# A change to a kernel

A Trainium2 kernel in raw Bass. Each change is traced through the code before it is run; then its result is given, and at the end why.

## The inputs

From the reference program:

~~~python
D_MODEL = 1024
BATCH = 1
SEQ = 512
DEPTH = 1
DEC_BATCH = 8
DEC_SEQ = 4
PAST_LEN = 2048
PAGE_SIZE = 128
HEAD_DIM = 64
H_SB = 8
H_DIL = 8
D_SB = H_SB * HEAD_DIM
D_DIL = H_DIL * HEAD_DIM
DIL_CONFIGS = ((128, 1), (512, 4), (2048, 16))
DIL_SPAN = 128
WIN_MAX = 2048
Q_BLOCK = 128
ROPE_THETA = 10000.0
SB_BIAS_INIT = -6.0
PEER_HEADS = 8
PEER_NKEYS = 128
PEER_N = PEER_NKEYS * PEER_NKEYS
PEER_DKEY = 256
PEER_TOPK = 16
PEER_TOKEN_BLOCK = 256
DN_ALPHA = (2.0 * DEPTH) ** 0.25
DN_BETA = (8.0 * DEPTH) ** -0.25
LN_EPS = 1e-5
kernel_name = 'hybrid_stickbreak_dilated_peer_step'
_drawn_inputs = setup_inputs
def setup_inputs(seed: int = 0) -> dict:
    key = jax.random.key(seed)
    ks = jax.random.split(key, 20)
    n_pages = PAST_LEN // PAGE_SIZE
    n_used = DEC_BATCH * n_pages
    n_pool = n_used + n_used // 4
    page_table = jax.random.permutation(ks[0], n_pool)[:n_used].reshape(DEC_BATCH, n_pages).astype(jnp.int32)
    n_buf = min(WIN_MAX, PAST_LEN)
    d_in = 3 * D_SB + 3 * D_DIL
    col_scale = jnp.concatenate([jnp.ones((2 * D_SB,)), jnp.full((D_SB,), DN_BETA),
                                 jnp.ones((2 * D_DIL,)), jnp.full((D_DIL,), DN_BETA)])
    w_in = jax.random.normal(ks[1], (D_MODEL, d_in), jnp.float32) * (D_MODEL ** -0.5) * col_scale[None, :]
    w_out = jax.random.normal(ks[2], (D_SB + D_DIL, D_MODEL), jnp.float32) * ((D_SB + D_DIL) ** -0.5) * DN_BETA
    return {
        'x_prompt': jax.random.normal(ks[3], (BATCH, SEQ, D_MODEL), jnp.float32),
        'x_sample': jax.random.normal(ks[4], (DEC_BATCH, DEC_SEQ, D_MODEL), jnp.float32),
        'cache_k_sb': jax.random.normal(ks[5], (n_pool, PAGE_SIZE, H_SB, HEAD_DIM), jnp.float32),
        'cache_v_sb': jax.random.normal(ks[6], (n_pool, PAGE_SIZE, H_SB, HEAD_DIM), jnp.float32) * DN_BETA,
        'page_table': page_table,
        'state_k_win': jax.random.normal(ks[7], (DEC_BATCH, n_buf, H_DIL, HEAD_DIM), jnp.float32),
        'state_v_win': jax.random.normal(ks[8], (DEC_BATCH, n_buf, H_DIL, HEAD_DIM), jnp.float32) * DN_BETA,
        'w_in': w_in,
        'w_out': w_out,
        'sb_logit_bias': SB_BIAS_INIT + 0.1 * jax.random.normal(ks[17], (H_SB,), jnp.float32),
        'ln1_g': 1.0 + 0.02 * jax.random.normal(ks[9], (D_MODEL,), jnp.float32),
        'ln1_b': 0.02 * jax.random.normal(ks[10], (D_MODEL,), jnp.float32),
        'peer_wq': jax.random.normal(ks[11], (D_MODEL, PEER_HEADS * PEER_DKEY), jnp.float32) * (D_MODEL ** -0.5),
        'peer_subkeys': jax.random.normal(ks[12], (2, PEER_NKEYS, PEER_DKEY // 2), jnp.float32) * ((PEER_DKEY // 2) ** -0.5),
        'peer_u': jax.random.normal(ks[13], (PEER_N, D_MODEL), jnp.float32) * (D_MODEL ** -0.5),
        'peer_v': jax.random.normal(ks[14], (PEER_N, D_MODEL), jnp.float32) * DN_BETA,
        'ln2_g': 1.0 + 0.02 * jax.random.normal(ks[15], (D_MODEL,), jnp.float32),
        'ln2_b': 0.02 * jax.random.normal(ks[16], (D_MODEL,), jnp.float32),
    }
def setup_inputs(seed=0):
    import zlib
    import numpy as np
    out = dict(_drawn_inputs(seed))
    spreads = {}
    factors = {'sb_logit_bias': 8.0, 'ln2_g': 2.86, 'ln2_b': 2.857}
    for name, (base, spread) in spreads.items():
        noise = np.random.default_rng([zlib.crc32(name.encode()), seed]).standard_normal(out[name].shape)
        drawn = base * np.exp(spread * noise) if base else spread * noise
        out[name] = jnp.asarray(drawn.astype(out[name].dtype))
    for name, factor in factors.items():
        out[name] = (out[name] * factor).astype(out[name].dtype)
    return out
~~~

## The kernel

This version passes the check below. Parts that the changes do not touch are left out, as marked.

~~~python
from contextlib import ExitStack
import numpy as np
import concourse.bass as bass
from concourse import mybir
F32 = mybir.dt.float32
F32R = mybir.dt.float32r
BF16 = mybir.dt.bfloat16
I32 = mybir.dt.int32
U32 = mybir.dt.uint32
ALU = mybir.AluOpType
ACT = mybir.ActivationFunctionType
AX_X = mybir.AxisListType.X
P = 128
# ... lines 14 to 16 left out
DB, DT = 8, 4
NS = DB * DT
N = SEQ + NS
NT = 5
NP = NT * P
H, HD = 8, 64
DH = H * HD
NPAIR = H // 2
PAGES = 16
N_POOL = 160
# ... lines 27 to 38 left out
SCALE = HD ** -0.5
# ... lines 40 to 42 left out
LOWEST = -3.0e38
# ... lines 44 to 52 left out
NW = NEAR + FAR
K_SLOTS = 8
# ... lines 55 to 64 left out
def constants():
    r = np.arange(P)
    ident = np.eye(P, dtype=np.float32)
    tri = (r[:, None] >= r[None, :]).astype(np.float32)
# ... lines 69 to 74 left out
        for dil in DILS[1:]:
# ... lines 76 to 106 left out
class Steps:
    def __init__(self, eng, sem):
        self.eng, self.sem, self.base, self.n = eng, sem, 0, 0
# ... lines 110 to 112 left out
    def wait(self, back=0):
        self.eng.wait_ge(self.sem, self.base + (self.n - back))
    def link(self, ins):
        self.do(ins)
        self.wait()
# ... lines 118 to 123 left out
def build(nc, x_prompt, x_sample, cache_k_sb, cache_v_sb, page_table, state_k_win, state_v_win,
# ... lines 125 to 128 left out
    with ExitStack() as ctx:
        kept = ctx.enter_context(nc.sbuf_tensor("kept", [P, KEPT], F32))
        pages_sb = ctx.enter_context(nc.sbuf_tensor("pages_sb", [1, DB * PAGES], I32))
        psum = ctx.enter_context(nc.psum_tensor("psum", [P, 8 * BANK], F32))
        gates_dram = nc.dram_tensor("gates_dram", [NCHUNK, P, NK * CHUNK], F32).ap()
        gelu_dram = nc.dram_tensor("gelu_dram", [SETS, P, ND], F32).ap()
        made = {}
# ... lines 136 to 142 stand in the diff
                 "dotted": "x_high", "added": "x_low", "rows_gelu": "proj_ready", "rows_gated": "qk_ready",
                 "u_rows_in_0": "sample_apart", "u_rows_in_1": "sb_logits", "u_rows_in_2": "x_t_ready",
# ... lines 145 to 151 stand in the diff
                made[name] = ctx.enter_context(nc.semaphore(name))
            return made[name]
# ... lines 154 to 170 left out
        def bank(b, n=1):
            return psum[:, b * BANK:(b + n) * BANK]
        x_nat = take(NT * D).rearrange("p (t d) -> p t d", t=NT)
        sq = take(5 * P)
        ident, tri, ones, diag, iota = (sq[:, i * P:(i + 1) * P] for i in range(5))
# ... lines 176 to 180 left out
        v_n = {k: take(NT * DH).rearrange("p (t d) -> p t d", t=NT) for k in ("sb", "dil")}
        q_s = {k: take(H * NS).rearrange("p (h s) -> p h s", h=H) for k in ("sb", "dil")}
        k_s = {k: take(NPAIR * NS).rearrange("p (c s) -> p c s", c=NPAIR) for k in ("sb", "dil")}
# ... lines 184 to 191 left out
        over = sem("stage_over")
        WITHOUT_POOL = (1, 4)
        stage = {}
        def end_stage(eng):
            name = eng.engine
            stage[name] = stage.get(name, 0) + 1
            if eng is nc.gpsimd and stage[name] in WITHOUT_POOL:
                return
            eng.drain().then_inc(over, 1)
            eng.wait_ge(over, 5 * stage[name] - len([n for n in WITHOUT_POOL if n <= stage[name]]))
# ... lines 202 to 210 stand in the diff
        steps = {}
        def own_steps(eng, name):
            if name not in steps:
                steps[name] = Steps(eng, sem(f"{name}_step"))
# ... lines 215 to 226 left out
        GROUPS = ("q_sb", "k_sb", "q_dil", "k_dil", "v_sb", "v_dil")
# ... lines 228 to 235 left out
        def proj_out(c, half, t):
            kind = GROUPS[c].split("_")[1]
# ... lines 238 to 240 left out
        def _(sp):
            sp.dma_start(sq, square).then_inc(sem("square_in"), 16)
            for t in range(4):
                sp.dma_start(x_nat[:, t, :], x_rows[:, t, :]).then_inc(sem(X_IN[t]), 16)
            sp.wait_ge(sem("tail_cleared"), 1)
            sp.dma_start(x_nat[0:NS, 4, :], xs_rows).then_inc(sem("small_in"), 16)
            sp.dma_start(cos_sb, cosine).then_inc(sem("angles_in"), 16)
            sp.dma_start(sin_sb, sine).then_inc(sem("angles_in"), 16)
            sp.dma_start(pages_sb[:, :], page_table.rearrange("b j -> (b j)").rearrange("(o n) -> o n", o=1))\
              .then_inc(sem("pages_in"), 16)
            for g in range(NG_IN):
                for e in range(2):
                    if g >= 1:
                        sp.wait_ge(sem("w_low"), 2 * (g - 1) + e + 1)
                    sp.dma_start(w_sb[e], w_in_g[2 * COLUMN[GROUPS[g // 2]] + g % 2, e]).then_inc(sem(f"w_in_{e}"), 16)
# ... lines 256 to 296 left out
                    pe.wait_ge(sem("proj_copied"), 10 * c + 10)
# ... lines 298 to 316 left out
                            pe.wait_ge(sem("proj_copied"), u - 3)
# ... lines 318 to 330 left out
        def _(act):
# ... lines 332 to 347 left out
            def q_copy(c):
                kind = GROUPS[c].split("_")[1]
# ... lines 350 to 370 left out
                            .then_inc(sem("proj_copied"), 1)
# ... lines 372 to 375 left out
        def _(dve):
# ... lines 377 to 384 left out
            def qk_copy(c):
                kind = GROUPS[c].split("_")[1]
# ... lines 387 to 398 left out
                dve.wait_ge(sem("proj_copied"), 10 * c + 10)
# ... lines 400 to 445 left out
        for engine in programs:
# ... lines 447 to 460 left out
        bias = small[:, 0:8]
# ... lines 462 to 482 left out
        def _(sp):
            sp.dma_start(bias, sb_logit_bias.rearrange("(o h) -> o h", o=1).to_broadcast([P, H]))\
              .then_inc(sem("counts_in"), 16)
            sp.dma_start(counts, count_prompt.rearrange("p (t k) -> p t k", t=4)).then_inc(sem("counts_in"), 16)
            window(sp, 0, 0, kw_first, "kw_in")
        @part("pool")
        def _(pool):
            pool.wait_ge(sem("counts_in"), 2 * 16)
            for n in range(MOVED):
                move_state(pool, n)
            pool.wait_ge(sem("v_sb_out"), 2 * 16)
            pool.wait_ge(sem("v_dil_out"), (1 + DB) * 16)
# ... lines 495 to 515 left out
                last.then_inc(sem("sb_out"), 1)
# ... lines 517 to 536 left out
        def _(act):
# ... lines 538 to 547 left out
                act.wait_ge(sem("sb_out"), h + 1)
# ... lines 549 to 552 left out
            for h in range(H):
# ... lines 554 to 556 left out
                act.activation(sb_z[h % 3], sb_z[h % 3], ACT.Exp).then_inc(sem("sb_weights"), 1)
# ... lines 558 to 561 left out
        def _(dve):
            dve.wait_ge(sem("counts_in"), 2 * 16)
            def logits(h):
                dve.wait_ge(sem("sb_scores"), h + 1)
                if h >= 3:
                    dve.wait_ge(sem("sb_out"), h - 2)
# ... lines 568 to 578 left out
            for h in range(H):
                if h + 1 < H:
                    logits(h + 1)
                dve.wait_ge(sem("sb_sums"), h + 1)
                dve.tensor_tensor(sb_z[h % 3], sb_z[h % 3], bank(3, 3)[:, 0:WIDE], ALU.subtract)\
# ... lines 584 to 589 stand in the diff
        dl_max, dl_neg, dl_sum, dl_inv = ([small[:, 64 + 16 * i + 4 * e:68 + 16 * i + 4 * e] for e in range(2)]
                                          for i in range(4))
        assert place[0] <= WORK + 6 * WIDE
        @part("pe")
        def _(pe):
            def scores(h):
                if h >= 1:
                    pe.wait_ge(sem("dl_logits"), 4 * h)
                else:
                    pe.wait_ge(sem("sb_logits"), H)
                    pe.wait_ge(sem("sb_exponents"), H)
# ... lines 601 to 604 left out
            def weigh(h):
# ... lines 606 to 614 left out
                last.then_inc(sem("dl_out"), 1)
# ... lines 616 to 631 left out
        def _(act):
            def exps(h):
                act.wait_ge(sem("dl_neg"), h + 1)
                for qb in range(KB):
                    a = PT_AT[qb] * P
                    x = dl_p[h % 2][:, a:a + (qb + 1) * P]
                    act.activation(x, x, ACT.Exp, bias=dl_neg[h % 2][:, qb:qb + 1],
                                   accum_out=dl_sum[h % 2][:, qb:qb + 1]).then_inc(sem("dl_exp"), 1)
            exps(0)
            for h in range(H):
                if h + 1 < H:
                    exps(h + 1)
                act.wait_ge(sem("dl_turn"), h + 1)
                if h >= 2:
                    act.wait_ge(sem("dl_out"), h - 1)
                act.activation(dl_t[h % 2], bank(4, 3)[:, 0:WIDE], ACT.Copy).then_inc(sem("dl_turned"), 1)
        @part("dve")
        def _(dve):
            dve.wait_ge(sem("counts_in"), 2 * 16)
            def logits(h):
# ... lines 652 to 655 left out
                    dve.wait_ge(sem("sb_out"), H - 1 + h)
                for qb in range(KB):
                    a, w = PT_AT[qb] * P, (qb + 1) * P
                    dve.tensor_tensor_reduce(out=dl_p[h % 2][:, a:a + w], in0=bank(qb)[:, 0:w], in1=counts[:, qb, 0:w],
                                             scale=SCALE, scalar=LOWEST, op0=ALU.add, op1=ALU.max,
                                             accum_out=dl_max[h % 2][:, qb:qb + 1]).then_inc(sem("dl_logits"), 1)
                dve.wait_ge(sem("dl_logits"), 4 * h + 4)
                dve.tensor_scalar(dl_neg[h % 2], dl_max[h % 2], -1.0, None, ALU.mult).then_inc(sem("dl_neg"), 1)
            def scale(h):
                dve.wait_ge(sem("dl_inverse"), h + 1)
                dve.wait_ge(sem("dl_out"), h + 1)
# ... lines 667 to 671 left out
            for h in range(H):
# ... lines 673 to 677 left out
                dve.reciprocal(dl_inv[h % 2], dl_sum[h % 2]).then_inc(sem("dl_inverse"), 1)
# ... lines 679 to 682 left out
        def _(pe):
            pe.wait_ge(sem("dl_out_scaled"), H)
            for t in range(4):
                for half in range(2):
                    u = 2 * t + half
                    if u >= 4:
                        pe.wait_ge(sem("o_t_copied"), u - 3)
                    for c in range(4):
                        last = pe.transpose(bank(u % 4)[:, c * P:(c + 1) * P],
                                            o_nat[:, t, (4 * half + c) * P:(4 * half + c + 1) * P], ident)
                    last.then_inc(sem("o_t_ready"), 1)
        @part("act")
        def _(act):
            act.wait_ge(sem("k_dil_out"), (1 + DB) * 16)
            for u in range(8):
                t, half = u // 2, u % 2
                act.wait_ge(sem("o_t_ready"), u + 1)
                act.activation(o_t[:, 4 * half:4 * half + 4, t * P:(t + 1) * P],
# ... lines 701 to 707 stand in the diff
        def to_rows(a):
            return a.rearrange("(o d) -> o d", o=1).to_broadcast([P, D])
        def norm_first(dve, st, x, g, count, r=P):
            for half in range(2):
                st.do(dve.bn_stats(stats[0:r, half, :], x[:, half * 512:(half + 1) * 512]))
            st.wait()
# ... lines 714 to 716 left out
        def norm_second(dve, st, x, b, count, r=P):
            dve.wait_ge(sem("deviation"), count)
            st.link(dve.reciprocal(inverse[0:r], deviation[0:r]))
            dve.scalar_tensor_tensor(x, x, inverse[0:r], b[0:r], ALU.mult, ALU.add).then_inc(sem("normed"), 1)
        def layer_norm(dve, st, x, g, b, count, r=P):
            norm_first(dve, st, x, g, count, r)
            norm_second(dve, st, x, b, count, r)
        HT = H * DT
        SW = PAGES * HT
# ... lines 726 to 737 stand in the diff
        ss_z = take(SW + HT)
        new_z, new_p = (take(DB * HT) for _ in range(2))
        new_e = ss_e[:, 0:DB * HT]
        QUAD = 4
        QUADS = PAGES // QUAD
        k_turned = [take(QUAD * DH).rearrange("p (c n) -> p c n", c=NPAIR) for _ in range(2)]
        q_page = take(HT)
        quad_rows = take(QUAD * P)
        page_logits = take(SW)
        mask_sb = page_logits[:, 0:DB * HT]
# ... lines 748 to 752 left out
        dw_rows = take(P)
        window_sb = take(WK)
        fresh_sb = take(DB * NS)
# ... lines 756 to 758 left out
        wo_sb = wo_tensor[:, :].rearrange("p (k n) -> p k n", k=KD)
        kw = work_era.enter_context(nc.sbuf_tensor("state_keys", [P, NW * DH], F32))[:, :].rearrange("p (m c) -> p m c", m=NW)
# ... lines 761 to 768 stand in the diff
        def pair_rows(pair):
            return slice(pair * 32, pair * 32 + PH_ROWS)
        def pair_heads(pair):
# ... lines 772 to 777 stand in the diff
        def more(b):
            return not (isinstance(b, int) and b >= DB - 1)
# ... lines 780 to 783 left out
        def _(sp):
            sp.dma_start(mask_sb[0:NS, :], mask_new).then_inc(sem("masks_in"), 16)
            sp.dma_start(window_sb, count_window).then_inc(sem("masks_in"), 16)
            sp.dma_start(fresh_sb, count_fresh).then_inc(sem("masks_in"), 16)
            for to, frm in ((row_g1, ln1_g), (row_b1, ln1_b)):
                sp.dma_start(to, to_rows(frm)).then_inc(sem("norms_in"), 16)
            def window_keys(b):
                sp.wait_ge(sem("kw_turned"), b + 1)
                window(sp, b, 0, kw, "kw_in")
            def window_values(b):
                sp.wait_ge(sem("dw_out"), b + 1)
# ... lines 795 to 804 stand in the diff
                        keys(b, K_SLOTS + s)
                    if s >= PAGES - K_SLOTS and pages and not (isinstance(b, int) and b == DB - 1):
                        keys(b + 1, s - (PAGES - K_SLOTS))
                    if s == 1 and more(b):
                        window_keys(b + 1)
                    if s == ROWS_AT and more(b):
# ... lines 811 to 825 stand in the diff
            pe.drain().then_inc(sem("quad_scored"), 2)
            pe.drain().then_inc(sem("quad_turned"), 1)
            pe.drain().then_inc(sem("values_used"), V_SLOTS)
            pe.drain().then_inc(sem("seq_out"), 1)
# ... lines 830 to 843 stand in the diff
                for pair in range(NPAIR):
                    last = pe.transpose(bank(j % 2)[:, pair * P:(pair + 1) * P],
                                        k_page[j % K_SLOTS][:, pair * P:(pair + 1) * P], ident)
# ... lines 847 to 861 left out
            def sums(b):
# ... lines 863 to 865 left out
                pe.matmul(bank(4), lhsT=ones, rhs=ss_c[:, HT:SW + HT], start=False, stop=True).then_inc(sem("seq_sums"), 1)
            def weigh(b, j):
# ... lines 868 to 873 left out
                for pair in range(NPAIR):
                    last = pe.matmul(bank(5)[pair_rows(pair), 0:P], lhsT=z_pages[:, j, pair_heads(pair)],
                                     rhs=v[:, pair_dims(pair)], start=(j == 0), stop=(j == PAGES))
                last.then_inc(sem("values_used" if j < PAGES else "seq_out"), 1)
            def turn_out(b):
                pe.wait_ge(sem("seq_rows"), b + 2)
                pe.wait_ge(sem("seq_stored"), 2 * b + 1)
                pe.wait_ge(sem("dw_stored"), 2 * min(b + 2, DB) + 1)
                pe.transpose(bank(4)[:, 0:P], pv_rows, ident).then_inc(sem("seq_turned"), 1)
# ... lines 883 to 893 stand in the diff
                    if 2 <= b <= 5:
# ... lines 895 to 906 left out
            def turn_weights(b):
                pe.wait_ge(sem("dw_scaled"), b + 1)
                for m in range(NW + 1):
                    w = P if m < NW else NS
                    last = pe.transpose(bank(6, 2)[0:w, m * P:(m + 1) * P], dw_p[:, m * P:m * P + w], ident)
                last.then_inc(sem("dw_turn"), 1)
# ... lines 913 to 919 stand in the diff
                        last = pe.matmul(bank(3)[pair_rows(pair), 0:P], lhsT=dw_t[:, m, pair_heads(pair)],
                                         rhs=v[:, pair_dims(pair)], start=(m == 0), stop=(m == NW))
# ... lines 922 to 936 stand in the diff
                    pe.wait_ge(sem("dw_turned"), t + 3)
# ... lines 938 to 942 left out
            def turn(b, pages, before):
                for s in range(PAGES):
                    if pages:
# ... lines 946 to 950 left out
                        if s == 0:
# ... lines 952 to 957 stand in the diff
                            weigh_window(b, ((0, 1, 2), (3, 4, 5), (6, 7))[s - OUT_W_AT])
# ... lines 959 to 979 left out
        def _(pool):
            def values(b, j):
                g = PAGES * b + j
                page = pool.value_load(pages_sb[0:1, g:g + 1], min_val=0, max_val=N_POOL - 1)
# ... lines 984 to 986 left out
            pool.wait_ge(sem("pages_in"), 16)
            for b in range(DB + 1):
                if b < DB:
# ... lines 990 to 993 left out
                    pool.tensor_copy(q_page.rearrange("p (h t) -> p h t", h=H), q_s["sb"][:, :, b * DT:(b + 1) * DT])\
# ... lines 995 to 998 left out
        @part("act")
# ... lines 1000 to 1009 stand in the diff
                if m < NW - 1:
# ... lines 1011 to 1022 stand in the diff
                act.activation(deviation, mean_var[:, 1:2], ACT.Sqrt, bias=eps).then_inc(sem("deviation"), 1)
            def quad_copy(b, g):
                act.wait_ge(sem("quad_scored"), QUADS * b + g + 3)
                act.wait_ge(sem("quad_turned"), QUADS * b + g + 1)
                act.activation(quad_rows, bank(2), ACT.Copy).then_inc(sem("quad_copied"), 1)
            def turn(b, pages, before):
                for s in range(PAGES):
                    if pages:
                        if s % QUAD == 0:
                            act.wait_ge(sem("quad_scored"), QUADS * b + s // QUAD + 1)
                        act.wait_ge(sem("page_turned"), PAGES * b + s + 1 + K_SLOTS)
                        act.activation(k_turned[s // QUAD % 2][:, :, s % QUAD * P:(s % QUAD + 1) * P], bank(s % 2).rearrange("p (c n) -> p c n", c=NPAIR), ACT.Copy)\
# ... lines 1035 to 1040 stand in the diff
                        if s >= KEYS_AT and (s - KEYS_AT) % 2 == 0 and more(b):
                            key_copy(b + 1, s - KEYS_AT)
# ... lines 1043 to 1046 left out
                    if s == 0:
# ... lines 1048 to 1050 left out
                        act.activation(ss_e, ss_e, ACT.Ln, bias=1.0).then_inc(sem("seq_log"), 1)
                    if s == EXP_AT:
                        act.wait_ge(sem("seq_exponents"), b)
                        act.activation(ss_z[:, 0:SW], ss_z[:, 0:SW], ACT.Exp).then_inc(sem("weights_ready"), 1)
# ... lines 1055 to 1058 left out
        def _(dve):
            st = own_steps(dve, "dve")
            dve.memset(eps, EPS).then_inc(sem("eps_set"), 1)
            dve.memset(bank(5)[:, 0:P], 0.0).then_inc(sem("banks_cleared"), 1)
            dve.memset(bank(6, 2), 0.0).then_inc(sem("banks_cleared"), 1)
            dve.memset(bank(2), 0.0).then_inc(sem("banks_cleared"), 1)
            st.link(dve.tensor_copy(bias_ht, bias.rearrange("p (h o) -> p h o", o=1).to_broadcast([P, H, DT])))
            st.do(dve.memset(new_z, 0.0))
            st.do(dve.memset(new_p, 0.0))
            flat_bias = small[:, 8:40]
# ... lines 1069 to 1084 stand in the diff
            dve.drain().then_inc(sem("seq_stored"), 1)
            dve.drain().then_inc(sem("dw_turned"), 1)
            dve.drain().then_inc(sem("dw_stored"), 1)
            dve.drain().then_inc(sem("dw_rows"), 1)
            def window_logits(b):
# ... lines 1090 to 1092 left out
                dve.tensor_tensor_reduce(out=dw_p[:, 0:WK], in0=bank(6, 2)[:, 0:WK], in1=window_sb,
                                         scale=SCALE, scalar=LOWEST, op0=ALU.add, op1=ALU.max, accum_out=dw_max)\
                    .then_inc(sem("dw_logits"), 1)
                st.wait()
# ... lines 1097 to 1101 left out
                dve.tensor_scalar(dw_top, dw_top, -1.0, None, ALU.mult).then_inc(sem("dw_top"), 1)
            def normalise(b):
# ... lines 1104 to 1106 left out
                dve.tensor_scalar(dw_p, dw_p, dw_inv, None, ALU.mult).then_inc(sem("dw_scaled"), 1)
# ... lines 1108 to 1111 left out
            def window_rows(b):
                dve.wait_ge(sem("dw_out"), b + 2)
                dve.tensor_copy(dw_rows, bank(3)[:, 0:P]).then_inc(sem("dw_rows"), 1)
            def window_store(b):
                dve.wait_ge(sem("dw_rows_turned"), b + 1)
                out = bank(4)[:, 0:P].rearrange("p (c n) -> p c n", c=NPAIR)
                for e in range(2):
                    r = slice(64 * e, 64 * e + 64)
                    dve.tensor_scalar(o_t[r, 4:8, bass.ds(b * DT + SEQ, DT)], out[r, :, e * DT:(e + 1) * DT],
                                      1.0, None, ALU.mult).then_inc(sem("dw_stored"), 1)
            def keep_quad(b, g):
# ... lines 1123 to 1125 left out
                dve.tensor_copy(page_logits[:, g * QUAD * HT:(g + 1) * QUAD * HT].rearrange("p (j c n) -> p j c n", j=QUAD, c=NPAIR),
                                bank(2).rearrange("p (j c n) -> p j c n", j=QUAD, c=NPAIR)[:, :, :, 0:PH_ROWS])\
# ... lines 1128 to 1133 stand in the diff
                                         ALU.mult, ALU.add).then_inc(sem("seq_logits"), 1)
                dve.tensor_scalar(ss_z[:, SW:SW + HT], by_b(new_z)[:, bass.ds(b, 1), :].rearrange("p o n -> p (o n)"),
# ... lines 1136 to 1149 stand in the diff
                    .then_inc(sem("residual"), 1)
            def window_step(b, s):
# ... lines 1152 to 1160 left out
                    window_store(b)
                if s > KEYS_AT and (s - KEYS_AT) % 2 == 1 and more(b):
# ... lines 1163 to 1168 stand in the diff
                        page_step(b, s)
                    if pages and s not in (TOP_AT, NORM_AT, KEYS_AT):
# ... lines 1171 to 1182 left out
            def page_step(b, s):
                if True:
                    if s == 0:
# ... lines 1186 to 1192 left out
                        for step in (2, 4, 8, 16):
                            w = SW + HT - step * HT
                            ins = dve.tensor_tensor(ss_c[:, 0:w], ss_c[:, 0:w], ss_c[:, step * HT:SW + HT], ALU.add)
# ... lines 1196 to 1202 left out
            def close(b, pages, before):
# ... lines 1204 to 1209 left out
                if before:
                    dve.wait_ge(sem("seq_turned"), b)
                    out = bank(4)[:, 0:P].rearrange("p (c n) -> p c n", c=NPAIR)
                    for e in range(2):
                        r = slice(64 * e, 64 * e + 64)
                        dve.tensor_scalar(o_t[r, 0:4, bass.ds((b - 1) * DT + SEQ, DT)], out[r, :, e * DT:(e + 1) * DT],
                                          1.0, None, ALU.mult).then_inc(sem("seq_stored"), 1)
            over_sequences(turn)
        for engine in programs:
# ... lines 1219 to 1233 left out
        def _(sp):
            for to, frm in ((row_g, ln1_g), (row_b, ln1_b)):
                sp.dma_start(to, to_rows(frm)).then_inc(sem("norms_in"), 16)
            sp.dma_start(keys_n, peer_subkeys.rearrange("c k d -> k c d")).then_inc(sem("small_in"), 16)
            for g in range(2):
                sp.dma_start(wq_sb[g], wq_g[g]).then_inc(sem(f"w_in_{g}"), 16)
        @part("pool")
        def _(pool):
            for n in range(MOVED, 2 * DB):
                for piece in range(PIECES):
                    move_state(pool, n, piece, PIECES)
        @part("pe")
        def _(pe):
            def turn(t):
                pe.wait_ge(sem("normed"), t + 1)
                for half in range(2):
                    u = 2 * t + half
                    if u >= 4:
                        pe.wait_ge(sem("h1_low"), u - 3)
                    for k in range(4):
                        last = pe.transpose(bank(4 + u % 4)[:, k * P:(k + 1) * P],
                                            x_nat[:, t, (4 * half + k) * P:(4 * half + k + 1) * P], ident)
                    last.then_inc(sem("h1_t_ready"), 1)
            for k in range(KD):
                for j in range(4):
                    last = pe.matmul(bank(0)[j * NS:(j + 1) * NS, 0:D // 4], lhsT=o_t[:, k, SEQ:N],
                                     rhs=wo_sb[:, k, j * (D // 4):(j + 1) * (D // 4)], start=(k == 0), stop=(k == KD - 1))
            last.then_inc(sem("mixed"), 1)
            for t in range(NT):
                turn(t)
        @part("act")
        def _(act):
            for t in range(NT):
                if t == 1:
                    act.wait_ge(sem("variance"), NT)
                    act.activation(deviation[0:NS], mean_var[0:NS, 1:2], ACT.Sqrt, bias=eps[0:NS]).then_inc(sem("deviation"), 1)
                for half in range(2):
                    u = 2 * t + half
                    act.wait_ge(sem("h1_t_ready"), u + 1)
                    if t < NTD:
                        act.activation(h1_f[:, 4 * half:4 * half + 4, t * P:(t + 1) * P],
                                       bank(4 + u % 4).rearrange("p (k n) -> p k n", k=4), ACT.Copy)
                    act.activation(h1_tile(0, slice(4 * half, 4 * half + 4), t),
                                   bank(4 + u % 4).rearrange("p (k n) -> p k n", k=4), ACT.Copy).then_inc(sem("h1_high"), 1)
# ... lines 1278 to 1300 left out
        for engine in programs:
# ... lines 1302 to 1326 left out
        def top16(dve, st, values, rest, out, index, n, chunk=None):
# ... lines 1328 to 1350 left out
        def _(sp):
            for g in range(2, NWQ):
                sp.wait_ge(sem("w_low"), 2 * NG_IN + g - 1)
                sp.dma_start(wq_sb[g % 2], wq_g[g]).then_inc(sem(f"w_in_{g % 2}"), 16)
# ... lines 1355 to 1545 left out
            def turn(t):
                pass
# ... lines 1548 to 1567 left out
        def _(pool):
            pool.wait_ge(sem("ijg_ready"), NT)
            for p in range(2):
                pool.indirect_dma_start(out=first_rows[p], out_offset=None, in_=peer_u,
                                        in_offset=bass.IndirectOffsetOnAxis(ap=idx_t[:, p:p + 1], axis=0))\
                    .then_inc(sem(f"u_rows_in_{p}"), 16)
# ... lines 1574 to 1606 left out
            def turn(t):
                pe.wait_ge(sem("ijg_ready"), t + 3)
                if t >= 2:
                    pe.wait_ge(sem("table_copied"), 4 * TILE_CHUNKS * (t - 1) + 3)
                for x in range(3):
                    last = pe.transpose(bank(0)[:, x * P:(x + 1) * P], ijg[:, x, :], ident)
                last.then_inc(sem("ijg_turn"), 1)
# ... lines 1614 to 1685 left out
            def turn(t):
                act.wait_ge(sem("ijg_turn"), t + 1)
                act.activation(ijg_t[:, :, t * P:(t + 1) * P], bank(0)[:, 0:3 * P].rearrange("p (x n) -> p x n", x=3), ACT.Copy)\
                    .then_inc(sem("ijg_turned"), 1)
# ... lines 1690 to 1905 left out
        def _(dve):
# ... lines 1907 to 1944 left out
            def add(q, p):
# ... lines 1946 to 2001 left out
        def _(act):
            for i, t in enumerate(LAST_ORDER):
                r = rows_of(t)
                act.wait_ge(sem("variance"), NT + i + 1)
                act.activation(deviation[0:r], mean_var[0:r, 1:2], ACT.Sqrt, bias=eps[0:r]).then_inc(sem("deviation"), 1)
        @part("dve")
        def _(dve):
            st = own_steps(dve, "dve")
            dve.wait_ge(sem("norms_in"), 6 * 16)
            dve.wait_ge(sem("added"), PLACES * SETS)
            for i, t in enumerate(LAST_ORDER):
                r = rows_of(t)
                if t == NT - 1:
                    dve.wait_ge(sem("f_turned"), 1)
                if t < NTD:
                    dve.wait_ge(sem("y_tile"), t + 1)
                f = y_t if t == NTD else bank(2 * t if t < NTD else 6, 2)[0:r]
                dve.scalar_tensor_tensor(x_nat[0:r, t, :], x_nat[0:r, t, :], ALPHA, f, ALU.mult, ALU.add).then_inc(sem("residual"), 1)
                dve.wait_ge(sem("residual"), NT + 3 + i + 1)
                layer_norm(dve, st, x_nat[0:r, t, :], row_g2, row_b2, NT + i + 1, r)
        @part("sp")
        def _(sp):
            for i, t in enumerate(LAST_ORDER):
                sp.wait_ge(sem("normed"), NT + i + 1)
                to = y_rows[t] if t < 4 else y_sample.rearrange("b t d -> (b t) d")
                sp.dma_start(to, x_nat[0:rows_of(t), t, :]).then_inc(sem("y_out"), 16)
        @part("sp")
        def _(sp):
            sp.wait_ge(sem("y_out"), NT * 16)
            sp.wait_ge(sem("window_moved"), (MOVED + (2 * DB - MOVED) * PIECES) * 16)
# ... lines 2032 to 2036 left out
        def _(eng):
            run(programs["sp"], eng)
        @block.tensor
        def _(eng):
            run(programs["pe"], eng)
        @block.scalar
        def _(eng):
            run(programs["act"], eng)
        @block.vector
        def _(eng):
            run(programs["dve"], eng)
        @block.gpsimd
        def _(eng):
            run(programs["pool"], eng)
# ... lines 2051 to 2055 left out
def kernel(**inputs):
# ... lines 2057 to 2063 left out
    for name, a in given.items():
        arrays[f"in_{name}_dram"] = a
        args.append(nc.dram_tensor(f"in_{name}_dram", a.shape, mybir.dt.from_np(a.dtype), kind="ExternalInput").ap())
    for i, shape in enumerate(_OUTS):
        args.append(nc.dram_tensor(f"out_{i}_dram", shape, F32, kind="ExternalOutput").ap())
# ... lines 2069 to 2071 left out
~~~

## The check

Each version is built for the chip and then run in the instruction-level simulator with its race detector on. The run must end, and the outputs must be finite and agree with the reference within bounds. A version can fail by a data race, a semaphore race, a deadlock, NaN or inf, wrong values, a read of memory that it has not written, or a refusal by the build. The simulator fills memory that was never written with NaN and refuses most reads of bytes that still belong to an earlier tile.

## Change 1, to the kernel above

~~~diff
--- before.py
+++ after.py
@@ -136,7 +136,6 @@
         AGAIN = {"early_in_0": "dl_out_scaled", "early_in_1": "dl_scores", "early_turned": "dl_turn",
                  "early_copied": "dl_turned", "early_hidden": "o_t_copied", "early_gelu": "o_t_ready",
                  "early_out_0": "x_prompt_in", "early_out_1": "counts_in",
-                 "dw_rows": "dl_neg", "dw_rows_turned": "dl_inverse", "vw_in": "dl_out",
                  "sample_scores": "tail_cleared", "sample_rows_in": "square_in",
                  "pick_made": "proj_copied", "best_less": "sb_scores", "gate_exp": "sb_weights",
                  "ijg_ready": "qk_copied_dve", "ijg_turn": "q_copied_act", "ijg_turned": "staged_cleared",
@@ -145,7 +144,7 @@
                  "u_rows_in_3": "angles_in", "u_rows_in_4": "roped", "v_rows_in_0": "sb_exponents",
                  "v_rows_in_1": "sb_log", "v_rows_in_2": "sb_out", "v_rows_in_3": "sb_out_copied",
                  "v_rows_in_4": "sb_softplus", "gates_in_0": "sb_sums", "gates_in_1": "dl_exp"}
-        ON_FROM = {"kw_in": ("x_in_1", 16)}
+        ON_FROM = {"kw_in": ("x_in_1", 16), "vw_in": ("x_in_2", 16), "dw_rows": ("x_in_3", 16)}
         def sem(name):
             name = AGAIN.get(name, ON_FROM.get(name, (name, 0))[0])
             if name not in made:
@@ -202,9 +201,6 @@
         def clear_semaphores(sp):
             for name in AGAIN.values():
                 sp.sem_clear(sem(name))
-            sp.drain().then_inc(sem("cleared"), 1)
-        def await_cleared(eng):
-            eng.wait_ge(sem("cleared"), 1)
         programs = {"sp": [], "pe": [], "act": [], "dve": [], "pool": []}
         def part(engine):
             return programs[engine].append
@@ -584,6 +580,23 @@
                     .then_inc(sem("sb_exponents"), 1)
                 if h + 1 < H:
                     softplus(h + 1)
+        k_page = [v_n[kind][:, t, :] for kind in ("sb", "dil") for t in range(K_SLOTS // 2)]
+        cache_k = cache_k_sb.rearrange("g p h d -> g p (h d)")
+        def key_page(sp, g):
+            page = sp.value_load(pages_sb[0:1, g:g + 1], min_val=0, max_val=N_POOL - 1)
+            sp.dma_start(k_page[g % K_SLOTS], cache_k[bass.ds(page, 1)].rearrange("o p c -> (o p) c"))\
+                .then_inc(sem(f"k_page_{g % K_SLOTS}"), 16)
+        @part("sp")
+        def _(sp):
+            sp.wait_ge(sem("pages_in"), 16)
+            sp.wait_ge(sem("sb_out"), H)
+            sp.wait_ge(sem("v_sb_out"), 2 * 16)
+            for j in range(K_SLOTS // 2):
+                key_page(sp, j)
+            sp.wait_ge(sem("dl_out"), H)
+            sp.wait_ge(sem("v_dil_out"), (1 + DB) * 16)
+            for j in range(K_SLOTS // 2, K_SLOTS):
+                key_page(sp, j)
         PT_AT = (0, 1, 3, 6)
         dl_p = [take(WIDE, WORK)] + [take(WIDE)]
         dl_t = [take(WIDE) for _ in range(2)]
@@ -701,7 +714,6 @@
                                bank(u % 4).rearrange("p (c n) -> p c n", c=4), ACT.Copy).then_inc(sem("o_t_copied"), 1)
         for engine in programs:
             programs[engine].append(end_stage)
-            programs[engine].append(clear_semaphores if engine == "sp" else await_cleared)
         stats = small[:, 64:76].rearrange("p (g s) -> p g s", g=2)
         mean_var, deviation, inverse = small[:, 80:82], small[:, 84:85], small[:, 88:89]
         eps = small[:, 92:93]
@@ -726,12 +738,12 @@
         SUMS_AT, EXP_AT, PV_AT = 4, 5, 6
         TOP_AT, EXP_W_AT, NORM_AT, TURN_W_AT, OUT_W_AT = 2, 3, 4, 5, 6
         KEYS_AT, ROWS_AT, STORE_AT = 9, 10, 11
+        NEW_LOG_AT, NEW_SOFTPLUS_AT, NEW_SUMS_AT, NEW_EXP_AT, NEW_WEIGHTS_AT = 1, 3, 4, 6, 7
         WK = NW * P
         V_SLOTS = 8
         PH_ROWS = 2 * DT
         work_era.close()
         take_in(work_era, "sample", ALL_COLUMNS - SAMPLE - KD * D - NW * DH)
-        k_page = [v_n[kind][:, t, :] for kind in ("sb", "dil") for t in range(K_SLOTS // 2)]
         v_page = [take(DH) for _ in range(V_SLOTS)]
         ss_e = take(SW)
         ss_p, ss_c = take(SW + HT), take(SW + HT)
@@ -761,8 +773,8 @@
         kw_t = take(NW * DH).rearrange("p (c n) -> p c n", c=NPAIR)
         row_g1, row_b1 = take(D), take(D)
         MIX_AT, NORM_1_AT, DEVIATION_AT, NORM_2_AT = 7, 11, 12, 13
+        new_bank = bank(5)[:, P:P + DB * HT]
         z_pages = ss_z.rearrange("p (j n) -> p j n", j=PAGES + 1)
-        cache_k = cache_k_sb.rearrange("g p h d -> g p (h d)")
         cache_v = cache_v_sb.rearrange("g p h d -> g p (h d)")
         def by_b(a):
             return a.rearrange("p (b n) -> p b n", b=DB)
@@ -772,6 +784,8 @@
             return slice(pair * PH_ROWS, (pair + 1) * PH_ROWS)
         def pair_dims(pair):
             return slice(pair * P, (pair + 1) * P)
+        def key_bank(b, m):
+            return bank(3 + m % 2 if b == 0 else 3)
         def over_sequences(turn):
             for b in range(DB + 1):
                 turn(b, b < DB, b >= 1)
@@ -795,10 +809,8 @@
                 window(sp, b, 1, vw, "vw_in")
             def keys(b, j):
                 g = PAGES * b + j
-                page = sp.value_load(pages_sb[0:1, bass.ds(g, 1)], min_val=0, max_val=N_POOL - 1)
                 sp.wait_ge(sem("page_turned"), g + 1)
-                sp.dma_start(k_page[j % K_SLOTS], cache_k[bass.ds(page, 1)].rearrange("o p c -> (o p) c"))\
-                    .then_inc(sem(f"k_page_{j % K_SLOTS}"), 16)
+                key_page(sp, g)
             def turn(b, pages):
                 for s in range(PAGES):
                     if s < PAGES - K_SLOTS and pages:
@@ -811,15 +823,10 @@
                         window_values(b + 1)
                     if isinstance(b, int) and b == 0 and s < KD:
                         sp.dma_start(wo_sb[:, s, :], w_out[s * P:(s + 1) * P, :]).then_inc(sem("w_out_in"), 16)
-            sp.wait_ge(sem("pages_in"), 16)
-            for j in range(K_SLOTS):
-                keys(0, j)
             window_values(0)
-            turn(0, True)
-            with sp.Fori(0, DB - 2) as i:
-                turn(i + 1, True)
-            turn(DB - 1, True)
-            turn(DB, False)
+            for b in range(DB + 1):
+                turn(b, b < DB)
+            clear_semaphores(sp)
         @part("pe")
         def _(pe):
             pe.drain().then_inc(sem("page_turned"), K_SLOTS)
@@ -830,14 +837,6 @@
             pe.drain().then_inc(sem("kw_turned"), 1)
             pe.drain().then_inc(sem("dw_out"), 1)
             pe.drain().then_inc(sem("dw_scores"), 1)
-            pe.wait_ge(sem("banks_cleared"), 3)
-            out = by_b(bank(6)[0:NS, 0:DB * HT])
-            for pair in range(NPAIR):
-                last = pe.matmul(out[:, :, pair * 8:(pair + 1) * 8].rearrange("p b (e t) -> p b e t", e=2),
-                                 lhsT=k_s["sb"][:, pair, :],
-                                 rhs=q_s["sb"][:, 2 * pair:2 * pair + 2, :].rearrange("p e (b t) -> p b e t", t=DT),
-                                 start=True, stop=True)
-            last.then_inc(sem("new_scores"), 1)
             def turn_page(b, j):
                 pe.wait_ge(sem(f"k_page_{j % K_SLOTS}"), 32 * b + 16 * (j // K_SLOTS) + 16)
                 pe.wait_ge(sem("page_copied"), PAGES * b + j + 1)
@@ -883,11 +882,13 @@
             def turn_keys(b, m):
                 if m == 0:
                     pe.wait_ge(sem("kw_in"), ON_FROM["kw_in"][1] + 64 * b + 64)
-                    pe.wait_ge(sem("dw_rows"), b + 1)
-                else:
+                    pe.wait_ge(sem("dw_rows"), ON_FROM["dw_rows"][1] + b + 1)
+                elif b == 0 and m >= 2:
+                    pe.wait_ge(sem(f"kw_copied_{m % 2}"), m // 2)
+                elif b >= 1:
                     pe.wait_ge(sem(f"kw_copied_{(m - 1) % 2}"), (4 - (m - 1) % 2) * b + (m - 1) // 2 + 1)
                 for pair in range(NPAIR):
-                    last = pe.transpose(bank(3)[:, pair * P:(pair + 1) * P], kw[:, m, pair * P:(pair + 1) * P], ident)
+                    last = pe.transpose(key_bank(b, m)[:, pair * P:(pair + 1) * P], kw[:, m, pair * P:(pair + 1) * P], ident)
                 last.then_inc(sem("kw_turned" if m == NW - 1 else "kw_turn"), 1)
             def window_scores(b, ranges):
                 if ranges[0][0] == 0:
@@ -913,7 +914,7 @@
             def weigh_window(b, ms):
                 if ms[0] == 0:
                     pe.wait_ge(sem("dw_turned"), b + 2)
-                    pe.wait_ge(sem("vw_in"), 64 * b + 64)
+                    pe.wait_ge(sem("vw_in"), ON_FROM["vw_in"][1] + 64 * b + 64)
                 for m in ms:
                     v = vw[:, m, :] if m < NW else v_n["dil"][:, 4, :]
                     for pair in range(NPAIR):
@@ -922,15 +923,23 @@
                 if ms[-1] == NW:
                     last.then_inc(sem("dw_out"), 1)
             def turn_rows(b):
-                pe.wait_ge(sem("dw_rows"), b + 2)
+                pe.wait_ge(sem("dw_rows"), ON_FROM["dw_rows"][1] + b + 2)
                 if not (isinstance(b, int) and b == 0):
                     pe.wait_ge(sem("seq_exponents"), b)
                 pe.transpose(bank(4)[:, 0:P], dw_rows, ident).then_inc(sem("dw_rows_turned"), 1)
             for m in range(NW):
                 turn_keys(0, m)
-            pe.wait_ge(sem("new_softplus"), 1)
-            pe.matmul(bank(7)[:, 0:DB * HT], lhsT=tri, rhs=new_p, start=True, stop=True).then_inc(sem("new_sums"), 1)
-            pe.wait_ge(sem("new_exponents"), 1)
+            out = by_b(new_bank[0:NS, :])
+            for pair in range(NPAIR):
+                last = pe.matmul(out[:, :, pair * 8:(pair + 1) * 8].rearrange("p b (e t) -> p b e t", e=2),
+                                 lhsT=k_s["sb"][:, pair, :],
+                                 rhs=q_s["sb"][:, 2 * pair:2 * pair + 2, :].rearrange("p e (b t) -> p b e t", t=DT),
+                                 start=True, stop=True)
+            last.then_inc(sem("new_scores"), 1)
+            pe.wait_ge(sem("banks_cleared"), 3)
+            def new_sums():
+                pe.wait_ge(sem("new_softplus"), 1)
+                pe.matmul(new_bank, lhsT=tri, rhs=new_p, start=True, stop=True).then_inc(sem("new_sums"), 1)
             def mix(t, k):
                 if k == 0:
                     pe.wait_ge(sem("w_out_in"), KD * 16)
@@ -952,6 +961,8 @@
                             window_scores(b, ((0, BANK),))
                         if s == 1:
                             window_scores(b, ((BANK, WK - BANK), (WK, NS)))
+                        if b == 0 and s == NEW_SUMS_AT:
+                            new_sums()
                         if s == TURN_W_AT:
                             turn_weights(b)
                         if OUT_W_AT <= s < OUT_W_AT + 3:
@@ -1000,10 +1011,14 @@
         def _(act):
             st = own_steps(act, "act")
             act.drain().then_inc(sem("page_copied"), 2)
-            act.wait_ge(sem("new_logits"), 1)
-            st.link(act.activation(new_e[0:NS], new_z[0:NS], ACT.Abs))
-            st.link(act.activation(new_e[0:NS], new_e[0:NS], ACT.Exp, scale=-1.0))
-            act.activation(new_e[0:NS], new_e[0:NS], ACT.Ln, bias=1.0).then_inc(sem("new_log"), 1)
+            def new_log():
+                act.wait_ge(sem("new_logits"), 1)
+                st.link(act.activation(new_e[0:NS], new_z[0:NS], ACT.Abs))
+                st.link(act.activation(new_e[0:NS], new_e[0:NS], ACT.Exp, scale=-1.0))
+                act.activation(new_e[0:NS], new_e[0:NS], ACT.Ln, bias=1.0).then_inc(sem("new_log"), 1)
+            def new_weights():
+                act.wait_ge(sem("new_exponents"), 1)
+                act.activation(new_z[0:NS], new_z[0:NS], ACT.Exp).then_inc(sem("new_weights"), 1)
             def key_copy(b, m):
                 if m == 0:
                     act.wait_ge(sem("dw_scores"), b + 1)
@@ -1011,12 +1026,10 @@
                     act.wait_ge(sem("kw_turn"), (NW - 1) * b + m + 1)
                 else:
                     act.wait_ge(sem("kw_turned"), b + 2)
-                act.activation(kw_t[:, :, m * P:(m + 1) * P], bank(3).rearrange("p (c n) -> p c n", c=NPAIR), ACT.Copy)\
+                act.activation(kw_t[:, :, m * P:(m + 1) * P], key_bank(b, m).rearrange("p (c n) -> p c n", c=NPAIR), ACT.Copy)\
                     .then_inc(sem("kw_copied_0"), 1)
             for m in range(0, NW, 2):
                 key_copy(0, m)
-            act.wait_ge(sem("new_exponents"), 1)
-            act.activation(new_z[0:NS], new_z[0:NS], ACT.Exp).then_inc(sem("new_weights"), 1)
             act.wait_ge(sem("eps_set"), 1)
             def deviate(t):
                 act.wait_ge(sem("variance"), t + 1)
@@ -1035,6 +1048,10 @@
                             .then_inc(sem("page_copied"), 1)
                         if s >= QUAD and s % QUAD == 0:
                             quad_copy(b, s // QUAD - 1)
+                        if b == 0 and s == NEW_LOG_AT:
+                            new_log()
+                        if b == 0 and s == NEW_WEIGHTS_AT:
+                            new_weights()
                         if s == EXP_W_AT:
                             act.wait_ge(sem("dw_top"), b + 1)
                             act.activation(dw_p, dw_p, ACT.Exp, bias=dw_top, accum_out=dw_sum).then_inc(sem("dw_exp"), 1)
@@ -1069,16 +1086,6 @@
             st.do(dve.memset(dw_t, 0.0))
             turned = bank(6, 2).rearrange("p (m c n) -> p m c n", m=NW + 1, c=NPAIR)
             weights = dw_t.rearrange("p m (c n) -> p m c n", c=NPAIR)
-            dve.wait_ge(sem("masks_in"), 3 * 16)
-            st.wait()
-            st.link(dve.tensor_tensor(by_b(mask_sb)[0:NS], by_b(mask_sb)[0:NS],
-                                      flat_bias[0:NS].rearrange("p (o n) -> p o n", o=1).to_broadcast([NS, DB, HT]), ALU.add))
-            dve.wait_ge(sem("new_scores"), 1)
-            dve.scalar_tensor_tensor(new_z[0:NS], bank(6)[0:NS, 0:DB * HT], SCALE, mask_sb[0:NS], ALU.mult, ALU.add)\
-                .then_inc(sem("new_logits"), 1)
-            dve.wait_ge(sem("new_log"), 1)
-            dve.scalar_tensor_tensor(new_p[0:NS], new_z[0:NS], 0.0, new_e[0:NS], ALU.max, ALU.add)\
-                .then_inc(sem("new_softplus"), 1)
             dve.drain().then_inc(sem("seq_logits"), 1)
             dve.drain().then_inc(sem("quad_kept"), 1)
             dve.drain().then_inc(sem("seq_rows"), 1)
@@ -1128,6 +1135,8 @@
                     .then_inc(sem("quad_kept"), 1)
             def logits(b):
                 dve.wait_ge(sem("quad_kept"), QUADS * b + QUADS + 1)
+                if b == 0:
+                    dve.wait_ge(sem("new_weights"), 1)
                 dve.scalar_tensor_tensor(ss_z[:, 0:SW].rearrange("p (j n) -> p j n", j=PAGES),
                                          page_logits.rearrange("p (j n) -> p j n", j=PAGES), SCALE,
                                          flat_bias.rearrange("p (o n) -> p o n", o=1).to_broadcast([P, PAGES, HT]),
@@ -1136,14 +1145,24 @@
                                   1.0, None, ALU.mult).then_inc(sem("seq_logits"), 1)
             def key_copy(b, m):
                 dve.wait_ge(sem("kw_turn"), (NW - 1) * b + m + 1)
-                dve.tensor_copy(kw_t[:, :, m * P:(m + 1) * P], bank(3).rearrange("p (c n) -> p c n", c=NPAIR))\
+                dve.tensor_copy(kw_t[:, :, m * P:(m + 1) * P], key_bank(b, m).rearrange("p (c n) -> p c n", c=NPAIR))\
                     .then_inc(sem("kw_copied_1"), 1)
             for m in range(1, NW, 2):
                 key_copy(0, m)
-            dve.wait_ge(sem("new_sums"), 1)
-            dve.tensor_tensor(new_z[0:NS], new_z[0:NS], bank(7)[0:NS, 0:DB * HT], ALU.subtract)\
-                .then_inc(sem("new_exponents"), 1)
-            dve.wait_ge(sem("new_weights"), 1)
+            dve.wait_ge(sem("masks_in"), 3 * 16)
+            st.wait()
+            st.link(dve.tensor_tensor(by_b(mask_sb)[0:NS], by_b(mask_sb)[0:NS],
+                                      flat_bias[0:NS].rearrange("p (o n) -> p o n", o=1).to_broadcast([NS, DB, HT]), ALU.add))
+            dve.wait_ge(sem("new_scores"), 1)
+            dve.scalar_tensor_tensor(new_z[0:NS], new_bank[0:NS], SCALE, mask_sb[0:NS], ALU.mult, ALU.add)\
+                .then_inc(sem("new_logits"), 1)
+            def new_softplus():
+                dve.wait_ge(sem("new_log"), 1)
+                dve.scalar_tensor_tensor(new_p[0:NS], new_z[0:NS], 0.0, new_e[0:NS], ALU.max, ALU.add)\
+                    .then_inc(sem("new_softplus"), 1)
+            def new_exponents():
+                dve.wait_ge(sem("new_sums"), 1)
+                dve.tensor_tensor(new_z[0:NS], new_z[0:NS], new_bank[0:NS], ALU.subtract).then_inc(sem("new_exponents"), 1)
             def residual(t):
                 dve.wait_ge(sem("mixed"), t + 1)
                 dve.scalar_tensor_tensor(x_nat[:, t, :], x_nat[:, t, :], ALPHA, bank(6, 2), ALU.mult, ALU.add)\
@@ -1163,6 +1182,10 @@
                     key_copy(b + 1, s - KEYS_AT)
             def turn(b, pages, before):
                 for s in range(PAGES):
+                    if b == 0 and s == NEW_SOFTPLUS_AT:
+                        new_softplus()
+                    if b == 0 and s == NEW_EXP_AT:
+                        new_exponents()
                     if pages and s in (TOP_AT, NORM_AT, KEYS_AT):
                         window_step(b, s)
                     if before:
~~~

### Trace

1. Hunks in diff order.
 - `AGAIN` loses `dw_rows`, `dw_rows_turned` and `vw_in`. `ON_FROM` puts `vw_in` on `x_in_2` and `dw_rows` on `x_in_3`, both from 16.
 - The `cleared` handshake is deleted.
 - SP gets a stage-2 part that loads key pages 0 to 7 into `k_page`, which is tiles 0 to 3 of `v_n`.
 - The clear leaves the start of the sample stage.
 - New step constants, `new_bank` (bank 5, columns 128 to 383) and `key_bank` (bank 3 or 4 for b = 0) appear.
 - SP: `keys` calls `key_page`, the loop is unrolled, and the clear runs last.
 - PE: new-token scores move after the key transposes, `turn_keys` gets new waits, and `new_sums` moves to step 4.
 - ACT: `new_log` goes to step 1 and `new_weights` to step 7.
 - DVE: masks and `new_logits` follow the key copies, `new_softplus` goes to step 3, `new_exponents` to step 6, and `logits(0)` waits for `new_weights`.

2. Can a clear wipe a semaphore still in use? SP runs `clear_semaphores(sp)` after its sample loop, while the other engines are still in that stage. The cleared names (`sb_out`, `dl_scores`, `counts_in` and so on) are waited on in stages 1 and 2. The stage-2 `end_stage` takes a drain and an increment of `over` from all five engines, since `WITHOUT_POOL = (1, 4)` omits Pool only at stages 1 and 4. All those waits therefore precede the clear.

3. Are new names of cleared semaphores used in the sample stage? The printed sample code uses only `dw_rows`, `dw_rows_turned` and `vw_in` of the old keys, and exactly those left `AGAIN`. The new part waits on `dl_out`, which is no longer a value to be cleared. The other keys serve later work. The stage-3 `eng.drain().then_inc(over, 1)` on SP follows the clear, so later users are ordered after it.

4. Rebased counts. `x_in_t` gets 16 from the x load. For b = 0, `vw_in` is waited to 16 + 64, for b = 7 to 16 + 512. `dw_rows` is 17 after DVE's drain, matching `turn_keys(0, 0)`. After `window_rows(0)` it is 18, matching `turn_rows(0)` (16 + 0 + 2) and `turn_keys(1, 0)` (16 + 1 + 1). The `X_IN` definition is left out; `ON_FROM["kw_in"]` already relied on `x_in_1` at 16. `dw_rows_turned` starts at zero under its own name, and its wait is `b + 1`. One semaphore is added and `cleared` is gone, so the total is level.

5. Early key pages: do the loads overwrite live V? Pages 0 to 3 land on `v_n["sb"]` tiles 0 to 3. SP first waits for `sb_out` at H, the last stick-breaking PE read, and for `v_sb_out` at 32, the stores. Pages 4 to 7 wait for `dl_out` at H and `v_dil_out` at 9·16. Tile 4 is not in `k_page`, so `v_n["dil"][:, 4, :]` survives. `pages_in` is waited for before `value_load`. No overlap remains.

6. Could SP's long waits stall stage 2? The only printed stage-2 SP part issues bias, counts and window loads before the new part, so dilated attention does not need SP afterwards. The issuer of the V stores is left out; Pool already waits for both counts in this stage.

7. Page counting. `k_page_s` is 16 after the early load, and PE's `turn_page(0, j)` needs 16 for j < 8. `keys(0, 8)` waits for `page_turned` at 9, which is 8 from the drain plus page 0 transposed. It reloads slot 0 to 32, and PE page 8 needs 32. For b = 1, page 0 needs 48, which is its third load. At b = 7 the guard stops the next sequence. Since 16b is a multiple of 8, `g % K_SLOTS` is `j % K_SLOTS`. Pool's `values` already makes static `value_load` calls, so the unrolled form has a counterpart.

8. Key transposes for b = 0, NW = 7. m = 0 writes bank 3, m = 1 bank 4 with no wait. m = 2 waits for `kw_copied_0` at 1, the ACT copy of m = 0 from bank 3. m = 3 waits for `kw_copied_1` at 1, DVE's copy of m = 1. m = 4, 5 and 6 need 2, 2 and 3, each the previous occupant of that bank. For b = 1, m = 1 waits for `kw_copied_0` at 5, after four even copies of b = 0. Could bank 4 be in other use at the start? DVE's memsets touch banks 2, 5, 6 and 7 only. Its next writer `turn_rows(0)` needs `dw_rows` at 18, which DVE reaches after `key_copy(0, 5)`.

9. Does the score matmul into bank 5 collide with `dve.memset(bank(5)[:, 0:P], 0.0)`? The PE wait for `banks_cleared` now comes after the scores. The Trainium skill's PSUM page says that two engines on one bank and quadrant collide even at disjoint columns. However, PE's `turn_keys(0, 0)` comes first and waits for `dw_rows` at 17. That increment sits on `dve.drain()`, issued after all three memsets, and a drain waits until the engine is idle. The memset is finished.

10. Bits and later writers in bank 5. The four score matmuls have `start=True` at disjoint columns; a later one clears bits but not data, as the PSUM page states, and none accumulates. `new_sums` overwrites all 128 partitions of columns 128 to 383 after `new_softplus`, which DVE issues after reading the scores. Page-value accumulation in columns 0 to 127 starts for sequence 0 in turn 1, so no group is open. `weigh` then follows `logits(0)`, which comes after `new_exponents` has read the bank. The deleted PE wait for `new_exponents` is covered for bank 5, and banks 6 and 7 no longer hold these sums.

11. Data of the new-token chain. DVE's `new_logits` waits for masks and `new_scores`; `keep_quad` overwrites `mask_sb` at step 6, after DVE's step-3 wait for `new_log`, which ACT signals only after its wait for `new_logits`. ACT writes `new_e` (in `ss_e`) at step 1 with links between operations; DVE reads it at step 3 after `new_log`. ACT next uses `ss_e` in turn 1, after `logits(0)`. `new_exponents` rewrites `new_z` after ACT's final logarithm, and ACT exponentiates after that. `logits(0)` waits for `new_weights`, so all copies from `new_z` are final. Rows 32 to 127 of `new_z` and `new_p` are zeroed earlier; `st.wait()` precedes the logits.

12. Can the new steps cycle? DVE step 3 waits for ACT step 1, which waits for `new_logits` before the turns and early page transposes. PE step 4 waits for DVE step 3. DVE step 6 waits for PE step 4, ACT step 7 waits for DVE step 6, and DVE's close waits for ACT step 7. Window dependencies fit: ACT step 3 needs DVE step 2, which needs PE step 1; PE step 5 needs DVE step 4, which needs ACT step 3. ACT's step-4 quad copy needs PE's scoring of pages 0 to 3, whose copies are issued by ACT step 3. Every printed edge goes to an earlier point. Some quad placement lines are left out.

13. No printed fault remains. The riskiest access is the score matmul into bank 5 ahead of `banks_cleared`, closed by the `dw_rows` wait on DVE's drain. The other exposed one is the early load over `v_n`, closed by `sb_out`, `dl_out` and the store waits. The residual risk is in hidden uses of reused semaphore names. The forecast is a pass.

Verdict before the run: it passes the check (chance of passing: 80 in 100).

### Result

The version passed the check. It also gave the right result on a Trainium2 chip.

## Why change 1 passed

A near version failed with a data race:

~~~text
RaceCondition: Single-core race (core 0)
WRITE(attention) without proper synchronization with prior op READ(attention) that updates v_sb_out to 16, but this WRITE only waited on v_sb_out >= 0. Both are SDMA packets (numbered per (queue, engine) ring, over the whole run, in the order their producers registered them): prior is packets on SWDGE queue 0 (qPoolDynamic) engines 0,1,2,3,4,5,6,7,8,9,10,11,12,13,14,15 (#11 on engine 0); current is packets on HWDGE queue of SP (qSPDynamicHW) engines 0,1,2,3,4,5,6,7,8,9,10,11,12,13,14,15 (#39 on engine 0): different DMA queues, and nothing but a waited semaphore orders packets across queues. Re [cut]
[cut]
~~~

From that version to this one:

~~~diff
--- before.py
+++ after.py
@@ -591,7 +591,9 @@
             sp.wait_ge(sem("pages_in"), 16)
             sp.wait_ge(sem("sb_out"), H)
+            sp.wait_ge(sem("v_sb_out"), 2 * 16)
             for j in range(K_SLOTS // 2):
                 key_page(sp, j)
             sp.wait_ge(sem("dl_out"), H)
+            sp.wait_ge(sem("v_dil_out"), (1 + DB) * 16)
             for j in range(K_SLOTS // 2, K_SLOTS):
                 key_page(sp, j)
@@ -825,4 +827,5 @@
             for b in range(DB + 1):
                 turn(b, b < DB)
+            clear_semaphores(sp)
         @part("pe")
         def _(pe):
@@ -1258,5 +1261,4 @@
             for g in range(2):
                 sp.dma_start(wq_sb[g], wq_g[g]).then_inc(sem(f"w_in_{g}"), 16)
-            clear_semaphores(sp)
         @part("pool")
         def _(pool):
~~~

The place that could most easily have broken is the early key load. `k_page` is tiles 0 to 3 of `v_n["sb"]` and `v_n["dil"]`, so `key_page(sp, j)` overwrites values whose stores may still be reading them.

`sp.wait_ge(sem("sb_out"), H)` orders only the PE reads. The stores are other DMAs, and the lines that issue them are left out. The passing version adds `sp.wait_ge(sem("v_sb_out"), 2 * 16)` before pages 0 to 3, and `sp.wait_ge(sem("v_dil_out"), (1 + DB) * 16)` before pages 4 to 7.

The near version lacked both. The diff also moves `clear_semaphores(sp)` to the end of the sample loop, which the printed part of the message does not concern. The message reports a WRITE on SP's queue after a READ on the Pool queue "that updates v_sb_out to 16", where the write "only waited on v_sb_out >= 0". The pair is likely a V store and an early page load; the message gives queues and a semaphore, not the code lines. The matching race on the dilated tiles is not run by itself.

The deciding rule is in the message, that only a waited semaphore orders packets across queues. The Trainium skill's DMA page agrees: DMAs on different queues are unordered, and the full completion count is the ordering available.

The trace in hindsight. The forecast was right. Step 5 decided it: it paired `sb_out` with `v_sb_out` at 32, and `dl_out` with `v_dil_out` at 9·16 = 144, which are the waits whose absence broke the near version. Step 13 ranked bank 5 first and the early load second; the near run shows only the second being broken.



Steps 4, 6 and 12 lean on left-out lines: the `X_IN` list, the issuer of the V stores, and some quad placement. Step 13 left hidden reuse of semaphore names open. The pass settles those doubts for this version in the simulator, and the right result on the chip is a separate run.

To carry over. When a load is moved earlier into a buffer that an outgoing DMA store on another queue still reads, check that the load is ordered behind a wait for that store's full completion count, besides the compute engine's last read.
